# Feed-forward trip split on the Scalar and Vector engines, and the synchronisation of the final output tiles

A Trainium2 kernel in raw Bass, reviewed for correctness before it was run.

## The reference

~~~python
import jax
import jax.numpy as jnp
from jax import lax
import numpy as np
D_MODEL = 1024
BATCH = 1
SEQ = 128
DEPTH = 2
DEC_BATCH = 1
DEC_SEQ = 512
PAST_LEN = 128
GRID_W = 64
HEAD_DIM = 64
N_RET_HEADS = 8
N_NA_HEADS = 8
RET_WIDTH = N_RET_HEADS * HEAD_DIM
NA_WIDTH = N_NA_HEADS * HEAD_DIM
MIX_WIDTH = RET_WIDTH + NA_WIDTH
IN_WIDTH = 4 * RET_WIDTH + 3 * NA_WIDTH
D_FF = 2816
CONV_W = 3
CHUNK = 128
NA_KH_MAX = 8
NA_KW = 16
NA_QB = 16
NA_KB = 2 * NA_KW
ATTN_QBLOCK = 128
ROPE_BASE = 10000.0
EPS = 1e-6
NEG_INF = -1e9
kernel_name = "hymba_retention_natten_prefix_dit"
def _rmsnorm(x, g):
    xf = x.astype(jnp.float32)
    y = xf * lax.rsqrt(jnp.mean(xf * xf, axis=-1, keepdims=True) + EPS)
    return (y * g.astype(jnp.float32)).astype(x.dtype)
def _modulation(cond, ada_w, ada_b):
    m = jax.nn.silu(cond) @ ada_w + ada_b
    return jnp.split(m[:, None, :], 6, axis=-1)
def _split_proj(h, w_in):
    B, T, _ = h.shape
    p = h @ w_in
    cuts = [RET_WIDTH, 2 * RET_WIDTH, 3 * RET_WIDTH, 4 * RET_WIDTH,
            4 * RET_WIDTH + NA_WIDTH, 4 * RET_WIDTH + 2 * NA_WIDTH]
    rq, rk, rv, rg, nq, nk, nv = jnp.split(p, cuts, axis=-1)
    hr = lambda a: a.reshape(B, T, N_RET_HEADS, HEAD_DIM)
    hn = lambda a: a.reshape(B, T, N_NA_HEADS, HEAD_DIM)
    return hr(rq), hr(rk), hr(rv), rg, hn(nq), hn(nk), hn(nv)
def _rotate(x, pos):
    d = x.shape[-1]
    inv = jnp.power(ROPE_BASE, -jnp.arange(0, d, 2, dtype=jnp.float32) / d)
    ang = pos[:, None] * inv[None, :]
    cos = jnp.cos(ang)[None, :, None, :]
    sin = jnp.sin(ang)[None, :, None, :]
    xf = x.astype(jnp.float32)
    x1, x2 = xf[..., : d // 2], xf[..., d // 2:]
    return jnp.concatenate([x1 * cos - x2 * sin, x1 * sin + x2 * cos], axis=-1).astype(x.dtype)
def _rope_2d(x):
    T = x.shape[1]
    pos = jnp.arange(T)
    rows = (pos // GRID_W).astype(jnp.float32)
    cols = (pos % GRID_W).astype(jnp.float32)
    half = x.shape[-1] // 2
    return jnp.concatenate([_rotate(x[..., :half], rows), _rotate(x[..., half:], cols)], axis=-1)
def _retention_scan(q, k, v, log_gamma, s0):
    B, T, H, Dh = q.shape
    nc = T // CHUNK
    lg = log_gamma.astype(jnp.float32)
    pos = jnp.arange(CHUNK, dtype=jnp.float32)
    diff = pos[:, None] - pos[None, :]
    decay_in = jnp.where(diff >= 0, jnp.exp(lg[:, None, None] * jnp.maximum(diff, 0.0)), 0.0)
    q_dec = jnp.exp(lg[None, :] * (pos[:, None] + 1.0))
    k_dec = jnp.exp(lg[None, :] * (CHUNK - 1.0 - pos[:, None]))
    c_dec = jnp.exp(lg * CHUNK)
    def to_chunks(a):
        return a.astype(jnp.float32).reshape(B, nc, CHUNK, H, Dh).transpose(1, 0, 2, 3, 4)
    def step(s, qkv):
        qc, kc, vc = qkv
        scores = jnp.einsum('bihd,bjhd->bhij', qc, kc) * decay_in[None]
        inner = jnp.einsum('bhij,bjhe->bihe', scores, vc)
        cross = jnp.einsum('bihd,bhde->bihe', qc, s) * q_dec[None, :, :, None]
        s_new = s * c_dec[None, :, None, None] + jnp.einsum(
            'bjhd,bjhe->bhde', kc * k_dec[None, :, :, None], vc)
        return s_new, inner + cross
    s_fin, out = lax.scan(step, s0.astype(jnp.float32), (to_chunks(q), to_chunks(k), to_chunks(v)))
    out = out.transpose(1, 0, 2, 3, 4).reshape(B, T, H, Dh)
    return out, s_fin
def _bi_retention(q, k, v, g, lg_f, lg_b, s_f0, s_b0):
    B, T = q.shape[0], q.shape[1]
    q = q * (HEAD_DIM ** -0.5)
    o_f, s_f = _retention_scan(q, k, v, lg_f, s_f0)
    o_b, s_b = _retention_scan(jnp.flip(q, 1), jnp.flip(k, 1), jnp.flip(v, 1), lg_b, s_b0)
    o = o_f + jnp.flip(o_b, 1)
    mu = jnp.mean(o, axis=-1, keepdims=True)
    var = jnp.mean(jnp.square(o - mu), axis=-1, keepdims=True)
    o = ((o - mu) * lax.rsqrt(var + EPS)).reshape(B, T, RET_WIDTH).astype(g.dtype)
    return o * jax.nn.silu(g), s_f, s_b
def _context_attention(q, k, v):
    B, N, H, Dh = q.shape
    nb = N // ATTN_QBLOCK
    qb = q.reshape(B, nb, ATTN_QBLOCK, H, Dh).transpose(1, 0, 2, 3, 4)
    scale = HEAD_DIM ** -0.5
    def blk(qi):
        s = jnp.einsum('bqhd,bkhd->bhqk', qi, k).astype(jnp.float32) * scale
        p = jax.nn.softmax(s, axis=-1)
        return jnp.einsum('bhqk,bkhd->bqhd', p.astype(v.dtype), v)
    out = lax.map(blk, qb)
    return out.transpose(1, 0, 2, 3, 4).reshape(B, N, H * Dh)
def _neighbourhood_attention(q, k, v, ctx_k, ctx_v, rpb):
    B, T, H, Dh = q.shape
    rows = T // GRID_W
    kh = min(NA_KH_MAX, rows)
    ncb = GRID_W // NA_QB
    r = np.arange(rows)
    rs = np.clip(r - kh // 2, 0, rows - kh)
    row_idx = rs[:, None] + np.arange(kh)[None, :]
    dr_idx = row_idx - r[:, None] + NA_KH_MAX - 1
    jb = np.arange(ncb)
    kb = np.clip(jb * NA_QB - NA_KW // 2, 0, GRID_W - NA_KB)
    col_idx = kb[:, None] + np.arange(NA_KB)[None, :]
    qcol = jb[:, None] * NA_QB + np.arange(NA_QB)[None, :]
    cs = np.clip(qcol - NA_KW // 2, 0, GRID_W - NA_KW)
    col_ok = (col_idx[:, None, :] >= cs[:, :, None]) & (col_idx[:, None, :] < cs[:, :, None] + NA_KW)
    dc_idx = np.clip(col_idx[:, None, :] - qcol[:, :, None] + NA_KW - 1, 0, 2 * NA_KW - 2)
    L = kh * NA_KB
    scale = HEAD_DIM ** -0.5
    k_grid = k.reshape(B, rows, GRID_W, H, Dh)
    v_grid = v.reshape(B, rows, GRID_W, H, Dh)
    q_rows = q.reshape(B, rows, ncb, NA_QB, H, Dh).transpose(1, 0, 2, 3, 4, 5)
    rpb_f = rpb.astype(jnp.float32)
    def gather_rows(grid, ridx):
        g = grid[:, ridx][:, :, col_idx]
        return g.transpose(0, 2, 1, 3, 4, 5).reshape(B, ncb, L, H, Dh)
    def row_block(args):
        qr, ridx, dri = args
        kr = gather_rows(k_grid, ridx)
        vr = gather_rows(v_grid, ridx)
        bias = rpb_f[:, dri[None, None, :, None], dc_idx[:, :, None, :]]
        bias = jnp.where(col_ok[None, :, :, None, :], bias, NEG_INF).reshape(H, ncb, NA_QB, L)
        s_loc = jnp.einsum('bjqhd,bjlhd->bhjql', qr, kr).astype(jnp.float32) * scale + bias[None]
        s_ctx = jnp.einsum('bjqhd,bnhd->bhjqn', qr, ctx_k).astype(jnp.float32) * scale
        p = jax.nn.softmax(jnp.concatenate([s_loc, s_ctx], axis=-1), axis=-1)
        o = jnp.einsum('bhjql,bjlhd->bjqhd', p[..., :L].astype(vr.dtype), vr)
        o = o + jnp.einsum('bhjqn,bnhd->bjqhd', p[..., L:].astype(ctx_v.dtype), ctx_v)
        return o
    out = lax.map(row_block, (q_rows, jnp.asarray(row_idx, jnp.int32), jnp.asarray(dr_idx, jnp.int32)))
    return out.transpose(1, 0, 2, 3, 4, 5).reshape(B, T, H * Dh)
def _conv_ffn(h, w_up, conv_w, conv_b, w_down):
    T = h.shape[1]
    u = h @ w_up
    pad = CONV_W // 2
    up = jnp.pad(u, ((0, 0), (pad, pad), (0, 0)))
    u = sum(up[:, i:i + T] * conv_w[i] for i in range(CONV_W)) + conv_b
    a, gate = jnp.split(u, 2, axis=-1)
    return (jax.nn.silu(gate) * a) @ w_down
def _context_mixer(parts, lg_f, lg_b):
    rq, rk, rv, rg, nq, nk, nv = parts
    B = rq.shape[0]
    z = jnp.zeros((B, N_RET_HEADS, HEAD_DIM, HEAD_DIM), jnp.float32)
    ret, s_f, s_b = _bi_retention(rq, rk, rv, rg, lg_f, lg_b, z, z)
    na = _context_attention(nq, nk, nv)
    return jnp.concatenate([ret, na], axis=-1), (nk, nv, s_f, s_b)
def _latent_mixer(parts, lg_f, lg_b, rpb, ctx_k, ctx_v, s_f0, s_b0):
    rq, rk, rv, rg, nq, nk, nv = parts
    rq = _rope_2d(rq)
    rk = _rope_2d(rk)
    ret, _, _ = _bi_retention(rq, rk, rv, rg, lg_f, lg_b, s_f0, s_b0)
    na = _neighbourhood_attention(nq, nk, nv, ctx_k, ctx_v, rpb)
    return jnp.concatenate([ret, na], axis=-1), None
def _layer(x, cond, mixer, ada_w, ada_b, g_pre_mix, g_post_mix, g_pre_ffn, g_post_ffn,
           w_in, w_out, w_up, conv_w, conv_b, w_down):
    sh1, sc1, ga1, sh2, sc2, ga2 = _modulation(cond, ada_w, ada_b)
    h = _rmsnorm(x, g_pre_mix) * (1.0 + sc1) + sh1
    mixed, side = mixer(_split_proj(h, w_in))
    x = x + ga1 * _rmsnorm(mixed @ w_out, g_post_mix)
    h = _rmsnorm(x, g_pre_ffn) * (1.0 + sc2) + sh2
    x = x + ga2 * _rmsnorm(_conv_ffn(h, w_up, conv_w, conv_b, w_down), g_post_ffn)
    return x, side
def setup_inputs(seed: int = 0) -> dict:
    key = jax.random.key(seed)
    ks = jax.random.split(key, 24)
    f32 = jnp.float32
    def nrm(k, shape, scale):
        return scale * jax.random.normal(k, shape, f32)
    decay_base = jnp.log(jnp.power(2.0, 5.0 + jnp.arange(N_RET_HEADS, dtype=f32)) - 1.0)
    return {
        'x_prompt': nrm(ks[0], (BATCH, SEQ, D_MODEL), 1.0),
        'x_sample': nrm(ks[1], (DEC_BATCH, DEC_SEQ, D_MODEL), 1.0),
        'c': nrm(ks[2], (DEC_BATCH, D_MODEL), 1.0),
        'cache_na_k': nrm(ks[3], (DEC_BATCH, DEPTH, PAST_LEN, N_NA_HEADS, HEAD_DIM), 1.0),
        'cache_na_v': nrm(ks[4], (DEC_BATCH, DEPTH, PAST_LEN, N_NA_HEADS, HEAD_DIM), 1.0),
        'state_ret_fwd': nrm(ks[5], (DEC_BATCH, DEPTH, N_RET_HEADS, HEAD_DIM, HEAD_DIM), 0.5),
        'state_ret_bwd': nrm(ks[6], (DEC_BATCH, DEPTH, N_RET_HEADS, HEAD_DIM, HEAD_DIM), 0.5),
        'c_ctx': nrm(ks[7], (D_MODEL,), 1.0),
        'ada_w': nrm(ks[8], (DEPTH, D_MODEL, 6 * D_MODEL), 0.5 * D_MODEL ** -0.5),
        'ada_b': nrm(ks[9], (DEPTH, 6 * D_MODEL), 0.02),
        'g_pre_mix': 1.0 + nrm(ks[10], (DEPTH, D_MODEL), 0.05),
        'g_post_mix': 1.0 + nrm(ks[11], (DEPTH, D_MODEL), 0.05),
        'g_pre_ffn': 1.0 + nrm(ks[12], (DEPTH, D_MODEL), 0.05),
        'g_post_ffn': 1.0 + nrm(ks[13], (DEPTH, D_MODEL), 0.05),
        'w_in': nrm(ks[14], (DEPTH, D_MODEL, IN_WIDTH), D_MODEL ** -0.5),
        'ret_decay_fwd': decay_base + nrm(ks[15], (DEPTH, N_RET_HEADS), 0.1),
        'ret_decay_bwd': decay_base + nrm(ks[16], (DEPTH, N_RET_HEADS), 0.1),
        'na_rpb': nrm(ks[17], (DEPTH, N_NA_HEADS, 2 * NA_KH_MAX - 1, 2 * NA_KW - 1), 0.5),
        'w_out': nrm(ks[18], (DEPTH, MIX_WIDTH, D_MODEL), MIX_WIDTH ** -0.5),
        'w_up': nrm(ks[19], (DEPTH, D_MODEL, 2 * D_FF), D_MODEL ** -0.5),
        'conv_w': nrm(ks[20], (DEPTH, CONV_W, 2 * D_FF), CONV_W ** -0.5),
        'conv_b': nrm(ks[21], (DEPTH, 2 * D_FF), 0.02),
        'w_down': nrm(ks[22], (DEPTH, D_FF, D_MODEL), D_FF ** -0.5),
    }
def reference(x_prompt, x_sample, c, cache_na_k, cache_na_v, state_ret_fwd, state_ret_bwd, c_ctx,
              ada_w, ada_b, g_pre_mix, g_post_mix, g_pre_ffn, g_post_ffn, w_in,
              ret_decay_fwd, ret_decay_bwd, na_rpb, w_out, w_up, conv_w, conv_b, w_down):
    y_p = x_prompt
    ks_, vs_, sfs_, sbs_ = [], [], [], []
    for l in range(DEPTH):
        lg_f = jax.nn.log_sigmoid(ret_decay_fwd[l].astype(jnp.float32))
        lg_b = jax.nn.log_sigmoid(ret_decay_bwd[l].astype(jnp.float32))
        mixer = lambda parts, lg_f=lg_f, lg_b=lg_b: _context_mixer(parts, lg_f, lg_b)
        y_p, (k_l, v_l, sf_l, sb_l) = _layer(
            y_p, c_ctx[None, :], mixer, ada_w[l], ada_b[l], g_pre_mix[l], g_post_mix[l],
            g_pre_ffn[l], g_post_ffn[l], w_in[l], w_out[l], w_up[l], conv_w[l], conv_b[l], w_down[l])
        ks_.append(k_l)
        vs_.append(v_l)
        sfs_.append(sf_l.astype(x_prompt.dtype))
        sbs_.append(sb_l.astype(x_prompt.dtype))
    y_s = x_sample
    for l in range(DEPTH):
        lg_f = jax.nn.log_sigmoid(ret_decay_fwd[l].astype(jnp.float32))
        lg_b = jax.nn.log_sigmoid(ret_decay_bwd[l].astype(jnp.float32))
        mixer = (lambda parts, lg_f=lg_f, lg_b=lg_b, rpb=na_rpb[l], ck=cache_na_k[:, l], cv=cache_na_v[:, l],
                 sf0=state_ret_fwd[:, l], sb0=state_ret_bwd[:, l]:
                 _latent_mixer(parts, lg_f, lg_b, rpb, ck, cv, sf0, sb0))
        y_s, _ = _layer(
            y_s, c, mixer, ada_w[l], ada_b[l], g_pre_mix[l], g_post_mix[l],
            g_pre_ffn[l], g_post_ffn[l], w_in[l], w_out[l], w_up[l], conv_w[l], conv_b[l], w_down[l])
    new_na_k = jnp.stack(ks_, axis=1)
    new_na_v = jnp.stack(vs_, axis=1)
    new_ret_fwd = jnp.stack(sfs_, axis=1)
    new_ret_bwd = jnp.stack(sbs_, axis=1)
    return (y_p, y_s, new_na_k, new_na_v, new_ret_fwd, new_ret_bwd)
_drawn_inputs = setup_inputs
def setup_inputs(seed=0):
    import zlib
    import numpy as np
    out = dict(_drawn_inputs(seed))
    spreads = {}
    factors = {'state_ret_fwd': 8.0, 'state_ret_bwd': 8.0, 'conv_b': 5.187}
    for name, (base, spread) in spreads.items():
        noise = np.random.default_rng([zlib.crc32(name.encode()), seed]).standard_normal(out[name].shape)
        drawn = base * np.exp(spread * noise) if base else spread * noise
        out[name] = jnp.asarray(drawn.astype(out[name].dtype))
    for name, factor in factors.items():
        out[name] = (out[name] * factor).astype(out[name].dtype)
    return out
~~~

## The kernel before

This version passed the check below.

Parts that the change does not touch are left out, as marked.

~~~python
from contextlib import ExitStack
import numpy as np
import concourse.bass as bass
from concourse import mybir
F32 = mybir.dt.float32
F32R = mybir.dt.float32r
ACT = mybir.ActivationFunctionType
ALU = mybir.AluOpType
AX = mybir.AxisListType
P = 128
D = 1024
DEPTH = 2
CTX = 128
LAT = 512
TOK = CTX + LAT
NT = TOK // P
TH = 2 * P
GAP = 2
TZ = TOK + 2 * GAP
MZ = TOK + GAP
HZ = TZ // 2
N0 = 3 * P + GAP
KV = 4
GRID_W = 64
ROWS = LAT // GRID_W
DH = 64
H = 8
HP = H // 2
F = 2816
KD = D // P
KF = F // P
W = 512
NB_IN = 7
W_IN_COL = [0, 1, 2, 3, 6, 5, 4]
B_TOK = 5
EPS = 1e-6
NEG = -1e9
BIG = 3.0e38
SCALE = DH ** -0.5
CB = 16
CG = 8
NG = GRID_W // CG
NQB = GRID_W // CB
NC = NT - 1
SLOTS = 4
ADA = 6 * KD
ADA_FIRST = 2 * KD
ADA_MIX = 5 * KD
G_IN = NB_IN * 4
G_OUT = 2 * 4
G_UP = 2 * KF
G_ONE = 4
PAIR0 = G_ONE // 2
NSP = KF - PAIR0
PROD = 7
KT_KEPT = KF - 4
DOWN_KT = [[(2 * i, 2 * i + 1) for i in range(10)] + [(20,), (21,)],
           [(20,), (21,), (18, 19)] + [(2 * i, 2 * i + 1) for i in range(9)]]
G_HALF = len(DOWN_KT[0])
G_DOWN = 2 * G_HALF
GW = G_IN + G_OUT + G_ONE + G_DOWN
GS = ADA + G_IN + G_OUT + G_UP + G_DOWN
ROUNDS = GS // SLOTS
# ... lines 64 to 66 left out
HALF_K = KD // 2
LEAD_COLS = [(8, 0, 9, 1, 10, 2, 11, 3), (12, 4, 13, 5, 14, 6, 15, 7)]
LEAD_PE = (0, 1, 2, 4, 5)
LEAD_DVE = (8, 9, 10, 11, 3, 12, 13, 14, 6, 15, 7)
S_UP0 = G_IN + G_OUT + ADA - ADA_FIRST
S_DOWN0 = S_UP0 + G_UP
S_HALF = (G_DOWN + ADA_FIRST) // 2
assert GS % SLOTS == 0 and GW % SLOTS == 0 and S_HALF % SLOTS == 0 and S_DOWN0 + 2 * S_HALF == GS
assert S_UP0 % SLOTS == 0 and W_UP0 % SLOTS == 0
ORDER = ("wwww" "wwww" "waawaaww" "waawaawaawaa" "wwwwaa" "wwawaawaaaa" "wwaawaawwaawww" "waawaawaw")
W_POS = [i for i, kind in enumerate(ORDER) if kind == "w"]
A_POS = [i for i, kind in enumerate(ORDER) if kind == "a"]
# ... lines 79 to 91 left out
C_TAP, C_CB, C_AB, C_GM, C_GF, C_PM, C_PF = 0, 132, 176, 224, 232, 240, 248
NPAR = 256
GROUPS = HP + 1
PAIRS = [(g, i) for g in range(GROUPS) for i in range(NQB)]
NPU = len(PAIRS)
NMASK = 10 * CG
BIAS_Z = 3 * CG * ROWS
BIAS_W = 2 * BIAS_Z + 2 * P + 4 * CG * ROWS
VARIANTS = [(0, 3, 0), (BIAS_Z + P, 4, 3), (BIAS_W - BIAS_Z, 3, 7)]
# ... lines 101 to 118 left out
def build(nc, t):
    with ExitStack() as ctx:
        def sem(name):
            return ctx.enter_context(nc.semaphore(name))
        def sb(name, shape, dt=F32, stack=ctx):
            return stack.enter_context(nc.sbuf_tensor(name, shape, dt))
# ... lines 125 to 230 left out
        bank = [ctx.enter_context(nc.psum_tensor(f"bank{i}", [P, 512], F32)) for i in range(8)]
        PER, PRIME, LEAD = {}, {}, {}
# ... lines 233 to 266 left out
        norm_x = counted("norm_x", 2 * NT)
        norm_tp = counted("norm_tp", 2 * NT, 0, NT)
        norm_mod = counted("norm_mod", 2 * NT)
        norm_mod2 = counted("norm_mod2", 2 * NT)
        norm_hi = counted("norm_hi", 2 * NT, 0, NT)
        norm_lo = counted("norm_lo", 2 * NT, 0, NT)
        in_done = counted("in_done", B_TOK * (NT - 1))
        rope_part = counted("rope_part", 2 * 4 * 3)
        rope_done = counted("rope_done", 2 * NT)
        in_copied = counted("in_copied", 3 * NT)
        qk_tp = counted("qk_tp", 2 * NT)
        qk_T = counted("qk_T", 2 * NT)
        kq_T = counted("kq_T", 2 * HP)
        kd_done = counted("kd_done", 8)
        dt_lin = counted("dt_lin", 3)
        dt_exp = counted("dt_exp", 1)
        dt_done = counted("dt_done", 1)
        qexp_done = counted("qexp_done", 1)
        qf_done = counted("qf_done", NC)
        inc_mm = counted("inc_mm", NC - 1)
        sst_mul = counted("sst_mul", NC - 1)
        sst_done = counted("sst_done", NC - 1)
        ret_s = counted("ret_s", 2 * NT)
        ret_p = counted("ret_p", 2 * NT)
        ret_o = counted("ret_o", NT)
        ret_c = counted("ret_c", NC)
        ret_t = counted("ret_t", NC)
        st_mm = counted("st_mm", 1)
        st_done = counted("st_done", 1)
        gn_read = counted("gn_read", NT)
        gn_sum = counted("gn_sum", 2 * NT)
        gn_step = counted("gn_step", 3 * NT)
        gn_sq = counted("gn_sq", NT)
        gn_std = counted("gn_std", NT)
        ret_done = counted("ret_done", NT)
        bias_done = counted("bias_done", HP)
        mix_tp = counted("mix_tp", NT + GROUPS)
        mix_hi = counted("mix_hi", NT + GROUPS)
        mix_lo = counted("mix_lo", NT + GROUPS)
        na_s = counted("na_s", 2 * NPU)
        na_m = counted("na_m", 2 * NPU)
        na_e = counted("na_e", 2 * NPU)
        na_t = counted("na_t", 2 * NPU)
        na_p = counted("na_p", NPU)
        na_q = counted("na_q", NPU)
        na_av = counted("na_av", NPU)
        na_r = counted("na_r", GROUPS)
        na_c = counted("na_c", GROUPS)
        na_n = counted("na_n", GROUPS)
        gates_out = counted("gates_out", 16 * 4)
        gates_in = counted("gates_in", 16 * 5)
        y_done = counted("y_done", 4 * (NT - 1))
        y_sq = counted("y_sq", 4 * NT)
        y_copied = counted("y_copied", 2 * NT)
        y_base = counted("y_base", 2)
        post_std = counted("post_std", 2 * NT)
        post_rstd = counted("post_rstd", 2 * NT)
        post_y = counted("post_y", 2 * NT)
        x_half = sem("x_half")
        x_done = counted("x_done", 2 * NT, 2 * NT)
        tap_mid = counted("tap_mid", G_UP)
        tap_left = counted("tap_left", 2 * G_UP)
        conv_done = counted("conv_done", G_UP, 4)
        silu_done = counted("silu_done", KF)
        m_done = counted("m_done", KF, 2)
        mhi_done = counted("mhi_done", KF + KT_KEPT)
        mlo_done = counted("mlo_done", KF + KT_KEPT)
        gap_done = counted("gap_done", 1)
        pad_done = counted("pad_done", 1)
        s_sum_done = counted("s_sum_done", 4)
        s_hi_done = counted("s_hi_done", 4)
        s_lo_done = counted("s_lo_done", 4)
        t1_done = counted("t1_done", NSP)
        t2_done = counted("t2_done", NSP)
        t3_done = counted("t3_done", NSP)
        t4_done = counted("t4_done", NSP)
        blk_hi = counted("blk_hi", PROD * NSP)
        blk_lo = counted("blk_lo", 5 * NSP)
        blk_mm = counted("blk_mm", PROD * NSP)
        u1_done = counted("u1_done", NSP)
        c_sum = counted("c_sum", 5 * NSP)
        u4_done = counted("u4_done", NSP)
        c11_done = counted("c11_done", NSP)
        primed = sem("primed")
        gates = nc.dram_tensor("gates", [DEPTH, 2, 2, D], F32, kind="Internal").ap()
        na_v = nc.dram_tensor("na_v", [DEPTH, TOK, W], F32, kind="Internal").ap()
        block = ctx.enter_context(nc.Block())
        def at(s_, layer, n):
            return layer * PER[s_] + (n + PRIME[s_] + LEAD[s_])
        def full(s, layer):
            return raw_full[s % SLOTS], at(raw_full[s % SLOTS], layer, 16 * (s // SLOTS + 1))
        def freed(s, layer):
            return raw_free[s % SLOTS], at(raw_free[s % SLOTS], layer, s // SLOTS + 1)
        def stream_of(g):
            if g < W_OUT0:
                return stream_in(g // 4, g % 4)
            if g < W_UP0:
                return stream_out(g - W_OUT0)
            return g - W_UP0 + S_UP0 if g < W_DOWN0 else stream_down(g - W_DOWN0)
        halves = [(DH * (h % 2), h // 2) for h in range(H)]
        IN_BANKS = [(0, 4, 1, 5, 2), (3, 6, 0, 4, 1), (5, 2, 3, 6, 0), (5, 4, 6, 7, 0), (5, 4, 6, 7, 0)]
        DOWN_BANKS = IN_BANKS[0]
        def in_bank(b, tt):
            return IN_BANKS[b][tt]
        def qk_bank(b, tt):
            return in_bank(b, 3) if tt % 2 else 7
        qk_blocks = [0, 1]
        MIX_TILES = (1, 2, 3, 4, 0)
        MIX_BANKS = [7, 3, 7, 7, 7]
        KQ_BANKS = [(4, 5), (6, 7), (0, 1), (2, 3), (4, 5), (0, 1), (2, 3), (6, 7)]
        NA_S = [(0, 1), (2, 3)]
        NA_T = (4, 5)
        NA_O = (6, 7)
        RET_BANKS = (1, 2)
        RET_OUT = 3
        INC_BANKS = [1, 2, 3]
        ST_BANK = 3
        out_bank = [[0, 1, 2, 3, 4], [5, 6, 7, 4, 5]]
        FFN_TP = [(0, 1), (2, 3), (6, 7), (6, 7), (4, 5)]
        UP_BANKS = [(0, 4, 1, 5), (2, 6, 3, 7)]
        EARLY = 2
        def nth(i, e):
            return 2 * i + (e - PAIR0)
        def column_banks(i, e, g):
            a_, b_, c_, d_ = UP_BANKS[e]
            if i is None:
                return ((a_, b_), (c_, d_))[g] + (N0,)
            return ((b_, a_), (c_, d_))[g] + (HZ,)
        def pair_of(i, e):
            return e if i is None else 2 * i + e
        def after(i, e):
            return (i, 1) if e == 0 else (i + 1, 0)
        def spare(e):
            return m[:, KF - 1, 0:W] if e else t2_even[:]
        def block_source(n, e):
            a_, g_ = raw[:, 2 * e, :], raw[:, 2 * e + 1, :]
            return (a_[:, 0:W], spare(e), a_[:, 0:W], g_[:, 0:W], a_[:, W:2 * W], spare(e), g_[:, W:2 * W])[n]
        def block_of(w_, n):
            return w_[:, n // 2, n % 2 * W:(n % 2 + 1) * W]
        def pair_full(slot, i, layer):
            return raw_full[slot], at(raw_full[slot], layer, 16 * i + 16 * (S_UP0 // 4 + 1))
        def pair_freed(slot, i, layer):
            return raw_free[slot], at(raw_free[slot], layer, i + (S_UP0 // 4 + 1))
        def h_part(r, k):
            return h_all[:, HP * k:HP * (k + 1), HZ * r:HZ * (r + 1)]
        LEAD_TP = (3, 6)
        LEAD_ADA = 7
        MOD_DVE = [(0, 0), (0, 1), (1, 0), (1, 2), (1, 4)]
        MOD_ACT = [(0, 2), (0, 3), (0, 4), (1, 1), (1, 3)]
        def tp_banks(w, tt):
            return FFN_TP[tt] if w else ((3, 6, 7)[2 * tt % 3], (3, 6, 7)[(2 * tt + 1) % 3])
        @block.sync
        def _(sp_):
            def column(h, i):
                before = LEAD_COLS[0][i]
                if h and before in LEAD_PE:
                    sp_.wait_ge(lead_pe, LEAD_PE.index(before) + 1)
                elif h:
                    sp_.wait_ge(ada_part, LEAD_DVE.index(before) + 1)
                    sp_.wait_ge(lead_dve, LEAD_DVE.index(before) + 1)
                sp_.dma_start(lead[:, i, :], t["lead"][KD * h + i]).then_inc(lead_full[i], 16)
            def weight(g):
                sp_.wait_ge(raw_free[g], 1)
                sp_.dma_start(raw[:, g, :], t["stream"][g, 0:1, :, :].rearrange("o p n -> p (o n)")).then_inc(raw_full[g], 16)
            def tokens(tt):
                src = t["xs"][(tt - 1) * P:tt * P, :] if tt else t["xp"]
                sp_.dma_start(x[:, tt, :], src).then_inc(x_in[tt], 16)
            def stream(layer, first, last):
                with sp_.Fori(first, last) as r:
                    rnd = sp_.snap(r + layer * ROUNDS) if layer else r
                    for s in range(SLOTS):
                        src = t["stream"][s, bass.ds(rnd, 1), :, :].rearrange("o p n -> p (o n)")
                        sp_.wait_ge(raw_free[s], rnd + 1)
                        sp_.dma_start(raw[:, s, :], src).then_inc(raw_full[s], 16)
            sp_.dma_start(cond_row[0:P:32, :], t["cond"].rearrange("o (r n) -> (o r) n", r=4)).then_inc(cond_in, 16)
            sp_.dma_start(cond_T[:], t["cond_T"]).then_inc(cond_T_in, 16)
            for i in range(4):
                column(0, i)
            tokens(0)
            sp_.dma_start(ident[:], t["ident"]).then_inc(ident_in, 16)
            for i in range(4, KD):
                column(0, i)
            sp_.wait_ge(primed, 1)
            tokens(1)
            weight(0)
            sp_.dma_start(par[:], t["par"]).then_inc(gains_in, 16)
            weight(1)
            tokens(2)
            column(1, 0)
            column(1, 1)
            tokens(3)
            column(1, 2)
            column(1, 3)
            tokens(4)
            for i in range(4, KD):
                column(1, i)
            weight(2)
            weight(3)
            for dst, src in [(rope[:], t["rope"]), (dist[:], t["dist"]), (qpos[:], t["qpos"]),
                             (kpos[:], t["kpos"]), (masks[:], t["masks"])]:
                sp_.dma_start(dst, src).then_inc(const_in, 16)
            for layer in range(DEPTH):
                lay = slice(layer, layer + 1)
                for dst, src in [(dec[:, 0, :], t["dec_f"][lay].to_broadcast([P, H])),
                                 (dec[:, 1, :], t["dec_b"][lay].to_broadcast([P, H])),
                                 (st0[:], t["st0"][lay].rearrange("o p n -> p (o n)")),
                                 (ctx_kT[:], t["ctx_kT"][lay].rearrange("o p n -> p (o n)")),
                                 (ctx_v[:, :, 0:DH], t["ctx_v"][lay].rearrange("o p h d -> (o p) h d"))]:
                    sp_.dma_start(dst, src).then_inc(par_in, 16)
                stream(layer, 0 if layer else 1, ROUNDS)
            for tt in range(NT):
                dst = t["yp"] if tt == 0 else t["ys"][(tt - 1) * P:tt * P, :]
                sp_.wait_ge(x_half, tt + 1)
                sp_.dma_start(dst[:, 0:W], x[:, tt, 0:W]).then_inc(y_out, 16)
                sp_.wait_ge(x_done, at(x_done, DEPTH - 1, NT + tt + 1))
                sp_.dma_start(dst[:, W:D], x[:, tt, W:D]).then_inc(y_out, 16)
            sp_.wait_ge(y_out, 16 * 2 * NT)
            sp_.wait_ge(kv_out, 16 * 3 * DEPTH)
        MOD_PRE, MOD_ALL = 2, 5
        LG_ABS, LG_ALL = 2, 20
        @block.gpsimd
        def _(pool):
            for n, (s_, k) in enumerate((s_, k) for s_, k in PRIME.items() if k):
                pool.memset(prime[:, n:n + 1], 0.0).then_inc(s_, k)
            pool.memset(ones[:], 1.0).then_inc(ones_done, 1)
            for c0 in (P, MZ):
                pool.memset(aT_hi[:, :, c0:c0 + GAP].bitcast(F32), 0.0)
            pool.memset(eps[:], EPS).then_inc(primed, 1)
            def exponents(dst, d):
                return pool.tensor_tensor(
                    dst, dist[:, d, :].unsqueeze(1).unsqueeze(1).to_broadcast([P, 2, HP, P]),
                    lg[:, d, :].rearrange("p (i e) -> p e i", e=2).unsqueeze(3).to_broadcast([P, 2, HP, P]), ALU.mult)
            for layer in range(DEPTH):
                def decayed(dst, tt, d):
                    return pool.tensor_tensor(dst, tm[:, tt, :].rearrange("p (h d) -> p h d", h=H),
                                              kdec[:, d, :].unsqueeze(2).to_broadcast([P, H, DH]), ALU.mult)
                if layer:
                    pool.wait_ge(w_used, at(w_used, layer - 1, GW))
                pool.memset(aT_lo[:, :, MZ:TZ].bitcast(F32), 0.0)
                pool.memset(aT_lo[:, :, P:P + GAP].bitcast(F32), 0.0).then_inc(gap_done, 1)
                pool.wait_ge(kdec_done, at(kdec_done, layer, 1))
# ... lines 508 to 583 left out
        def tile_done(b, tt, layer):
            if tt < NT - 1:
                return in_done, at(in_done, layer, (NT - 1) * b + tt + 1)
            return w_used, at(w_used, layer, 4 * b + 4)
        def half_done(w, n, tt, layer):
            if tt < NT - 1:
                return y_done, at(y_done, layer, (NT - 1) * (2 * w + n) + tt + 1)
# ... lines 591 to 622 left out
        def _(act):
# ... lines 624 to 737 left out
            def tile_squares(w, n, tt, layer):
                b = DOWN_BANKS[tt] if w else out_bank[n][tt]
                i = 2 * NT * w + NT * n + tt
                act.wait_ge(*half_done(w, n, tt, layer))
                act.activation((sq_ffn if w else sq)[:, 0:W], bank[b][:], ACT.Square,
                               accum_out=ssq[:, n, tt:tt + 1]).then_inc(y_sq, 1)
                act.wait_ge(y_sq, at(y_sq, layer, i + 1))
                if n == 1:
                    act.wait_ge(y_base, at(y_base, layer, w + 1))
# ... lines 747 to 904 left out
            for layer in range(DEPTH):
# ... lines 906 to 1088 left out
                gate_silu(None, 1)
                with act.Fori(1, EARLY) as i:
                    for e in range(2):
                        column_mid(i, e, 0)
# ... lines 1093 to 1097 left out
                        gate_silu(i, e)
                with act.Fori(EARLY, NSP // 2) as i:
                    for e in range(2):
                        column_mid(i, e, 0)
# ... lines 1102 to 1154 left out
        def _(dve):
# ... lines 1156 to 1215 left out
            def decays(layer):
                n = LG_ABS
                lg_in = dec[:].rearrange("p a h -> p (a h)")
                T = [lgt[:, i, :] for i in range(4)]
# ... lines 1220 to 1291 left out
                i_.then_inc(qf_done, 1)
            def chunk_state(s, layer):
                if s == 1:
                    dve.wait_ge(kdec_done, at(kdec_done, layer, 1))
                else:
                    dve.wait_ge(sst_done, at(sst_done, layer, s - 1))
                parts = [(slice(0, DH), s - 1, s), (slice(DH, P), NC - s, NC - 1 - s)]
                for rows, old, new in parts:
                    src = st0[rows] if s == 1 else sst[rows, old]
                    i_ = dve.tensor_tensor(sst[rows, new], src, cdec[rows].unsqueeze(2).to_broadcast([DH, H, DH]), ALU.mult)
                i_.then_inc(sst_mul, 1)
                dve.wait_ge(sst_mul, at(sst_mul, layer, s))
                dve.wait_ge(inc_mm, at(inc_mm, layer, s))
                for rows, old, new in parts:
                    i_ = dve.tensor_tensor(sst[rows, new], bank[INC_BANKS[s - 1]][rows, :].rearrange("p (h e) -> p h e", h=H),
                                           sst[rows, new], ALU.add)
                i_.then_inc(sst_done, 1)
            def weigh_scores(c, layer):
                for e in range(2):
                    dve.wait_ge(ret_s, at(ret_s, layer, 2 * c + e + 1))
                    if c == 0:
                        dve.wait_ge(dt_done, at(dt_done, layer, 1))
                    if c >= 2:
                        dve.wait_ge(ret_o, at(ret_o, layer, c - 1))
                    dve.tensor_tensor(pr[:, c % 2, e], blk(bank[RET_BANKS[e]][:]), dtab[:, e],
                                      ALU.mult).then_inc(ret_p, 1)
            def retention_block(layer):
                split_lo(16, layer)
                chunk_state(1, layer)
                split_lo(17, layer)
                decay_queries(0, layer)
                chunk_state(2, layer)
                split_lo(18, layer)
                chunk_state(3, layer)
                weigh_scores(0, layer)
                decay_queries(1, layer)
                split_lo(19, layer)
                weigh_scores(1, layer)
            def retention(layer):
                ada(ADA_FIRST + 12, layer)
                ada(ADA_FIRST + 13, layer)
                for c in range(3):
                    split_lo(20 + c, layer)
                    centre(c, layer)
                    weigh_scores(c + 2, layer)
                    if c < 2:
                        decay_queries(c + 2, layer)
                    if c:
                        ada(ADA_FIRST + 13 + c, layer)
                ada(ADA_FIRST + 16, layer)
                split_lo(23, layer)
                ada(ADA_FIRST + 17, layer)
                centre(3, layer)
                for col in range(ADA_FIRST + 18, ADA_FIRST + 21):
                    ada(col, layer)
                centre(NC, layer)
                group_sums(layer)
                split_lo(24, layer)
            def centre(i, layer):
                tt = (i + 1) % NT
                dve.wait_ge(*((ret_t, at(ret_t, layer, i + 1)) if i < NC else (ret_o, at(ret_o, layer, NT))))
                o = bank[RET_OUT][:].rearrange("p (h d) -> p h d", h=H)
                dve.tensor_reduce(gn[:, 0, tt, :], o, AX.X, ALU.add).then_inc(gn_sum, 1)
                dve.wait_ge(gn_sum, at(gn_sum, layer, 2 * i + 1))
                dve.tensor_scalar(gn[:, 1, tt, :], gn[:, 0, tt, :], -1.0 / DH, None, ALU.mult).then_inc(gn_sum, 1)
                dve.wait_ge(gn_sum, at(gn_sum, layer, 2 * i + 2))
                dve.tensor_tensor(vt[:, tt], o, gn[:, 1, tt, :].unsqueeze(2).to_broadcast([P, H, DH]),
                                  ALU.add).then_inc(gn_read, 1)
            def mix_low(ns, layer):
                for n in ns:
                    dve.wait_ge(mix_hi, at(mix_hi, layer, n + 1))
                    dst = (slice(None), slice(0, HP), toks(MIX_TILES[n]))
                    dve.tensor_tensor(aT_lo[dst], blk(bank[MIX_BANKS[n]][:]), aT_hi[dst].bitcast(F32),
                                      ALU.subtract).then_inc(mix_lo, 1)
            def na_weigh(i, layer):
                g, jb = PAIRS[i]
                if g < HP and jb == 0:
                    dve.wait_ge(bias_done, at(bias_done, layer, g + 1))
                dve.wait_ge(na_s, at(na_s, layer, 2 * i + 2))
                if i >= 2:
                    dve.wait_ge(na_t, at(na_t, layer, 2 * i - 2))
                for e in range(2):
                    src, n = bank[NA_S[i % 2][e]], width_of(PAIRS[i])
                    if g == HP:
                        dve.tensor_reduce(nmax[:, i % 2, e:e + 1], src[:, 0:P], AX.X, ALU.max,
                                          negate=True).then_inc(na_m, 1)
                    else:
                        c0 = keys_of(jb)[0]
                        dve.tensor_tensor_reduce(sp[:, i % 2, e, 0:n], src[:, 0:n], bias[:, 2 * g + e, c0:c0 + n],
                                                 -1.0, BIG, ALU.add, ALU.min, nmax[:, i % 2, e:e + 1]).then_inc(na_m, 1)
            def copy_transposed(u, layer):
                n = P * len(spans_of(PAIRS[u]))
                dve.wait_ge(na_t, at(na_t, layer, 2 * u + 2))
                if u >= 2:
                    dve.wait_ge(na_av, at(na_av, layer, u - 1))
                dve.tensor_copy(pt[:, u % 2, 1, 0:n], bank[NA_T[1]][:, 0:n]).then_inc(na_q, 1)
            def group_sums(layer):
                for i in range(NT):
                    tt = (i + 1) % NT
                    dve.wait_ge(gn_sq, at(gn_sq, layer, i + 1))
                    dve.tensor_reduce(gn[:, 2, tt, :], tm[:, tt, :].rearrange("p (h d) -> p h d", h=H), AX.X,
                                      ALU.add).then_inc(gn_step, 1)
            def group_norm(layer):
                for i in range(NT):
                    tt = (i + 1) % NT
                    n = NT + 2 * i
                    dve.wait_ge(gn_std, at(gn_std, layer, i + 1))
                    dve.reciprocal(gn[:, 3, tt, :], gn[:, 3, tt, :]).then_inc(gn_step, 1)
                    dve.wait_ge(gn_step, at(gn_step, layer, n + 1))
                    x3 = vt[:, tt]
                    dve.tensor_tensor(x3, x3, gn[:, 3, tt, :].unsqueeze(2).to_broadcast([P, H, DH]),
                                      ALU.mult).then_inc(gn_step, 1)
                    dve.wait_ge(gn_step, at(gn_step, layer, n + 2))
                    dve.tensor_tensor(sg[:, tt, :], vt[:, tt].rearrange("p h d -> p (h d)"), sg[:, tt, :], ALU.mult).then_inc(ret_done, 1)
            def last_tile(tt, layer):
                i = NT + tt
                if tt == 0:
                    dve.wait_ge(gates_in, at(gates_in, layer, 80))
                else:
                    dve.wait_ge(x_done, at(x_done, layer, i))
                dve.wait_ge(y_sq, at(y_sq, layer, 3 * NT + tt + 1))
                dve.tensor_tensor(zt[:], bank[DOWN_BANKS[tt]][:], gb_ffn[:, 0 if tt == 0 else 1, :], ALU.mult).then_inc(post_y, 1)
                dve.wait_ge(post_std, at(post_std, layer, i + 1))
                dve.reciprocal(rstd[:, tt:tt + 1], std[:, tt:tt + 1]).then_inc(post_rstd, 1)
                dve.wait_ge(post_rstd, at(post_rstd, layer, i + 1))
                dve.scalar_tensor_tensor(x[:, tt, 0:W], y_ffn[:, tt, :], rstd[:, tt:tt + 1], x[:, tt, 0:W],
                                         ALU.mult, ALU.add).then_inc(x_half, 1)
                dve.wait_ge(post_y, at(post_y, layer, i + 1))
                dve.scalar_tensor_tensor(x[:, tt, W:D], zt[:], rstd[:, tt:tt + 1], x[:, tt, W:D],
                                         ALU.mult, ALU.add).then_inc(x_done, 1)
            def post_tile(w, tt, layer):
                y = y_ffn if w else y_mix
                if w and tt == 0:
                    dve.wait_ge(gates_in, at(gates_in, layer, 80))
                c, i = (0 if tt == 0 else 1), NT * w + tt
                dve.wait_ge(post_std, at(post_std, layer, i + 1))
                dve.reciprocal(rstd[:, tt:tt + 1], std[:, tt:tt + 1]).then_inc(post_rstd, 1)
                dve.wait_ge(post_rstd, at(post_rstd, layer, i + 1))
                if tt:
                    dve.wait_ge(x_done, at(x_done, layer, i))
                src = bank[DOWN_BANKS[tt] if w else out_bank[1][tt]][:]
                dve.scalar_tensor_tensor(x[:, tt, 0:W], y[:, tt, :], rstd[:, tt:tt + 1], x[:, tt, 0:W],
                                         ALU.mult, ALU.add)
                dve.scalar_tensor_tensor(zt[:], src, rstd[:, tt:tt + 1], gb_ffn[:, c, :] if w else gb_mix[:, c, W:D],
                                         ALU.mult, ALU.mult).then_inc(post_y, 1)
                dve.wait_ge(post_y, at(post_y, layer, i + 1))
                dve.tensor_tensor(x[:, tt, W:D], x[:, tt, W:D], zt[:], ALU.add).then_inc(x_done, 1)
            def turn_ffn(layer):
                def weight(c):
                    split_lo(W_UP0 + c, layer)
                def root(tt):
                    row_scale(1, tt, layer)
                def mod_(tt):
                    modulate(1, tt, layer)
                post_tile(0, 0, layer)
                root(0)
                post_tile(0, 1, layer)
                root(1)
                mod_(0)
                post_tile(0, 2, layer)
                mod_(1)
                root(2)
                low(1, 0, layer)
                low(1, 1, layer)
                mod_(2)
                weight(0)
                low(1, 2, layer)
                weight(1)
                post_tile(0, 3, layer)
                post_tile(0, 4, layer)
                root(3)
                weight(2)
                weight(3)
                root(4)
                mod_(3)
                dve.wait_ge(norm_mod2, at(norm_mod2, layer, NT + 3))
                dve.tensor_tensor(s_sum[:, 0], h_part(0, 0), h_part(0, 1), ALU.add).then_inc(s_sum_done, 1)
                low(1, 3, layer)
                mod_(4)
                dve.wait_ge(norm_mod, at(norm_mod, layer, 2 * NT))
                dve.wait_ge(s_sum_done, at(s_sum_done, layer, 1))
                dve.tensor_tensor(s_sum[:, 1], s_sum[:, 0], h_part(1, 0), ALU.subtract).then_inc(s_sum_done, 1)
                low(1, 4, layer)
            def turn_mix(layer):
                def root(tt):
                    row_scale(0, tt, layer + 1)
                def mod_(tt):
                    modulate(0, tt, layer + 1)
                def lo(tt):
                    low(0, tt, layer + 1)
                def weight(q):
                    split_lo(q, layer + 1)
                mod_pre(layer + 1)
                weight(0)
                weight(1)
                post_tile(1, 0, layer)
                post_tile(1, 1, layer)
                root(0)
                post_tile(1, 2, layer)
                root(1)
                mod_(0)
                lo(0)
                weight(2)
                weight(3)
                root(2)
                mod_(1)
                lo(1)
                mod_(2)
                post_tile(1, 3, layer)
                lo(2)
                root(3)
                post_tile(1, 4, layer)
                mod_(3)
                lo(3)
                root(4)
                mod_(4)
                rotate(0, (0,), layer + 1)
                lo(4)
            def first_half(w, layer):
                y, gb = (y_ffn, gb_ffn) if w else (y_mix, gb_mix)
                dve.wait_ge(gates_in, at(gates_in, layer, 48 if w else 16))
                for tt in range(NT):
                    dve.wait_ge(y_sq, at(y_sq, layer, 2 * NT * w + tt + 1))
                    dve.tensor_tensor(y[:, tt, :], bank[DOWN_BANKS[tt] if w else tt][:], gb[:, 1 if tt else 0, 0:W], ALU.mult).then_inc(y_copied, 1)
                dve.wait_ge(y_sq, at(y_sq, layer, 2 * NT * w + NT))
                dve.tensor_scalar(base[:], ssq[:, 0, :], 1.0 / D, EPS, ALU.mult, ALU.add).then_inc(y_base, 1)
            dve.wait_ge(primed, 1)
            def lead_products(n):
                col = LEAD_DVE[n]
                h = 1 if col in LEAD_COLS[1] else 0
                i = LEAD_COLS[h].index(col)
                dve.wait_ge(lead_full[i], 16 * (h + 1))
                if n:
                    dve.wait_ge(ada_part, n)
                dve.wait_ge(cond_silu, 3)
                dve.tensor_tensor_reduce(ada_sq[:], lead[:, i, :], cond[:, 0, :], 1.0, 0.0, ALU.mult, ALU.add,
                                         mod[:, col, 0:1]).then_inc(ada_part, 1)
                dve.wait_ge(cond_silu, 5)
                dve.tensor_tensor_reduce(lead[:, i, :], lead[:, i, :], cond[:, 1, :], 1.0, 0.0, ALU.mult, ALU.add,
                                         mod[:, col, 1:2]).then_inc(lead_dve, 1)
            def lead_mod(h):
# ... lines 1533 to 1606 left out
            for layer in range(DEPTH):
# ... lines 1608 to 1774 left out
                for n in range(2, 6):
                    block_low(n, 1, 1)
                with dve.Fori(1, EARLY) as i:
                    for e in range(2):
                        gate_early(i, e)
# ... lines 1780 to 1792 left out
                        block_low(5, i + 1, e)
                with dve.Fori(EARLY, NSP // 2) as i:
                    for e in range(2):
                        gate_early(i, e)
# ... lines 1797 to 1857 left out
        def _(pe):
# ... lines 1859 to 1862 left out
            def norm_transposes(w, tt, layer):
                i = NT * w + tt
                pe.wait_ge(norm_x, at(norm_x, layer, i + 1))
                for half, b in enumerate(tp_banks(w, tt)):
# ... lines 1867 to 1870 left out
                    elif tt < 2:
                        pe.wait_ge(y_copied, at(y_copied, layer, 2 * tt + half + 1))
                        pe.wait_ge(y_sq, at(y_sq, layer, 2 * tt + half + 1))
                    elif tt == 2:
                        pe.wait_ge(x_done, at(x_done, layer, 3))
# ... lines 1876 to 2168 left out
            def second_half(tt, qs, layer):
                tok = toks(tt)
                if tt == 3 and qs[0] == 0:
                    pe.wait_ge(y_copied, at(y_copied, layer, NT))
                    pe.wait_ge(y_sq, at(y_sq, layer, NT))
                if tt == 4 and qs[0] == 0:
                    pe.wait_ge(x_done, at(x_done, layer, 1))
# ... lines 2176 to 2237 left out
            for layer in range(DEPTH):
# ... lines 2239 to 2366 left out
                for n in range(2):
# ... lines 2368 to 2388 left out
                    for i in range(G_HALF - by_tile):
                        down_ready(i)
                        for tt in range(NT):
                            if i == 0 and n == 0:
                                pe.wait_ge(conv_done, at(conv_done, layer, G_UP - 3 + DOWN_BANKS[tt] % 4))
                            if i == 0:
                                pe.wait_ge(y_copied, at(y_copied, layer, NT * n + (tt + 1)))
                                pe.wait_ge(y_sq, at(y_sq, layer, NT * n + (NT + tt + 1)))
                            down_tile(i, tt)
                        if i == 0 and n == 0:
# ... lines 2399 to 2409 left out
def bind(nc, arrays, outs):
    a = {n: nc.dram_tensor("in_" + n, v.shape, mybir.dt.from_np(v.dtype), kind="ExternalInput").ap() for n, v in arrays.items()}
    for n, shape in outs.items():
        a[n] = nc.dram_tensor("out_" + n, shape, F32, kind="ExternalOutput").ap()
# ... lines 2414 to 2492 left out
OUTS = {"yp": (CTX, D), "ys": (LAT, D), "nk": (DEPTH, P, W), "nv": (DEPTH, P, W), "st": (DEPTH, P, H * DH)}
# ... lines 2494 to 2506 left out
~~~

## The change

The change tunes two stretches of the feed-forward phase. Raising `EARLY` from 2 to 9 makes eight of the nine rolled trips of the up-projection loop use the early instruction order on the Scalar and Vector engines, leaving one trip for the late order. In `last_tile`, the gate product `zt = bank * gb_ffn` needs only the finished matmul and not the sum of squares. It therefore waits on `half_done(1, 1, tt, layer)` and runs beside the Scalar engine's squares, which shortens the tail of the last layer.

~~~diff
--- before.py
+++ after.py
@@ -383,9 +383,9 @@
         ST_BANK = 3
         out_bank = [[0, 1, 2, 3, 4], [5, 6, 7, 4, 5]]
         FFN_TP = [(0, 1), (2, 3), (6, 7), (6, 7), (4, 5)]
         UP_BANKS = [(0, 4, 1, 5), (2, 6, 3, 7)]
-        EARLY = 2
+        EARLY = 9
         def nth(i, e):
             return 2 * i + (e - PAIR0)
         def column_banks(i, e, g):
             a_, b_, c_, d_ = UP_BANKS[e]
@@ -1408,9 +1408,9 @@
                 if tt == 0:
                     dve.wait_ge(gates_in, at(gates_in, layer, 80))
                 else:
                     dve.wait_ge(x_done, at(x_done, layer, i))
-                dve.wait_ge(y_sq, at(y_sq, layer, 3 * NT + tt + 1))
+                dve.wait_ge(*half_done(1, 1, tt, layer))
                 dve.tensor_tensor(zt[:], bank[DOWN_BANKS[tt]][:], gb_ffn[:, 0 if tt == 0 else 1, :], ALU.mult).then_inc(post_y, 1)
                 dve.wait_ge(post_std, at(post_std, layer, i + 1))
                 dve.reciprocal(rstd[:, tt:tt + 1], std[:, tt:tt + 1]).then_inc(post_rstd, 1)
                 dve.wait_ge(post_rstd, at(post_rstd, layer, i + 1))
~~~

## The check

The check is the build for the chip, then a run in the instruction-level simulator with its race detector on. The run must end, and the outputs must be finite and agree with the reference within bounds. The ways it can end:

A. it passes
B. a data race: two accesses to the same memory (SBUF, PSUM or DRAM) that nothing orders, a PSUM bank conflict among them
C. a semaphore race: a wait that different increments can meet, or an increment or clear that is not ordered with a wait and can change what the wait sees
D. deadlock or hang: instructions wait on each other for ever, whether the build finds the cycle, the simulator stops, or the run times out
E. NaN or inf turns up in an output or on the way
F. wrong values: finite, but they differ from the reference by more than the check allows
G. a read of memory that was never written or still holds another tile's data, or an access out of bounds
H. the build refuses the kernel: no space, an operand or instruction that the hardware rules do not allow, or a check of the builder such as low-precision accumulation
I. the chip stops the program with an error

## The review, before the run

**Last-tile PSUM reads (least trusted).** `last_tile` reads `bank[DOWN_BANKS[tt]]` on the Vector engine into `zt`. The same bank is read on the Scalar engine by `tile_squares(1, 1, tt, layer)`: `act.activation((sq_ffn if w else sq)[:, 0:W], bank[b][:], ACT.Square, ...)` with `b = DOWN_BANKS[tt]`. Its own increment index is `i = 2*NT*1 + NT*1 + tt`, so it raises `y_sq` to 3·NT+tt+1.

The removed wait was `y_sq` at exactly 3·NT+tt+1, so the Vector read used to start after the Scalar read had completed. The new wait is `half_done(1, 1, tt, layer)`, the very wait `tile_squares` opens with. Both engines are now released by the same PE increment.

The other waits do not restore the order:
- `gates_in` at 80 (tile 0) says nothing about this tile's square.
- `x_done` at NT+tt (tiles 1 to 4) covers only the previous tile.
- `post_std`, which does follow the square, is waited on only after the `zt` product has been issued.

With NT = 5, tile 0 makes it concrete. Both instructions read bank 0, all 128 partitions, 512 fp32 columns. By the Vector engine page's cycle table, the Scalar read takes about (172+512)/1.2 ≈ 570 ns and the Vector read about (120+512)/0.96 ≈ 658 ns. If both engines are waiting when PE finishes, they overlap almost completely. Neither writes the bank, but the Trainium skill's PSUM page says two engines on one bank and quadrant collide, Scalar read against Vector read included.

The rest of the kernel keeps this rule. `first_half` waits on `y_sq` before reading the bank, and `post_tile` waits on `post_std` first. `first_half` even repeats the wait at `2 * NT * w + NT` after its loop. In `second_half` PE waits on both `y_copied` and `y_sq` before reusing a bank, although the first now implies the second. This suggests the two reads once ran independently and were later serialised on purpose.

**EARLY.** NSP = 22 − 2 = 20, so the trips are 1 to 9. They used to split as `Fori(1, 2)` and `Fori(2, 10)`; now they split as `Fori(1, 9)` and `Fori(9, 10)`. Both ranges are non-empty, and both engines switch at the same trip. The visible `block_low(5, i+1, e)` in the early Vector loop reaches at most i+1 = 9, still a valid trip. The visible per-layer counts (`blk_hi`, `blk_lo`, `c_sum`, `silu_done`) do not depend on `EARLY`. The loop bodies are mostly hidden. An early body that lacked a wait needed only in later trips would be a second hazard, but nothing shown supports that.

**Semaphore values.** `half_done` is defined at build scope and is usable from the Vector block. For tt < 4 the value is `at(y_done, layer, 4*3+tt+1)`, at most 16 = `4 * (NT - 1)`. For tt = 4 it is whatever `tile_squares` already uses. PE does not depend on this Vector wait, so no cycle appears.

**Buffers.**
- `zt`: the previous tile's reader increments `x_done`, which tiles 1 to 4 wait on. Tile 0 waits on `gates_in` at 80, and the Scalar engine loads the last of those gates only after it has waited for the mixer's last `x_done`. Safe.
- `rstd`: still gated by `post_std` and `post_rstd`. Safe.
- `gb_ffn`: `gates_in` at 80, unchanged. Safe.
- `y_ffn` and `x_half`: untouched. The output DMA still waits on `x_half` and `x_done`.
- PE against the Vector read: the matmul is complete before either reader starts. Safe.

**Numerics and build.** Arithmetic, shapes and dtypes of the edited product are unchanged, and no new uninitialised read appears. If the simulator did not object to two reads of one bank, the values would be right, which is the main path to a pass.

Chances: A 0.14, B 0.77, C 0.01, D 0.03, E 0.01, F 0.02, G 0.005, H 0.005, I 0.01.

Forecast: B

## The result

The version failed with a data race.

~~~text
PsumBankConflict: PSUM bank conflict (core 0): Activation READ(bank0) and the earlier DVE READ(bank0) both use PSUM bank 0, partitions 0-31, and nothing orders them: the earlier instruction is DVE instruction #2276 and engine Activation is only synchronized with DVE instructions through #2275. Two engines may not access one 2048-byte PSUM bank within the same 32-partition quadrant at the same time, reads included and whether or not their bytes overlap (here partitions 0-127 on DVE and 0-127 on Activation): the bank is one single-ported RAM per partition and the hardware does not arbitrate. On trn2 the NEFF runs to completion and NRT reports TRAINIUM_NC_ERROR_TYPE_PSUM_COLLISION (NRT_EXEC_COMPLETED_WITH_ERR, code 1004), a colliding read can return corrupted data and a colliding Activation or DVE write is mostly dropped; measured for every pairing of a PE write, an Activation read or write and a DVE read or write in one block, clean across quadrants and across banks. Order the two with a semaphore wait, or put them on different banks. (neuron-cc's scheduler fences such pairs, in a pass concourse does not run; Tile serializes the accesses to each PSUM bank.)
Prior Instruction I-6401 : DVE TensorTensor wait:S[y_done]>=29 out=[dt.float32@zt_set:[[512, 128], [1, 512]]] in=[dt.float32@bank0_set:[[512, 128], [1, 512]], dt.float32@gb_ffn_set:[[1024, 128], [1, 512]]] op=AluOpType.mult  update:S[post_y]++1
Current Instruction I-3154 : ACT Activation wait:S[y_done]>=29 out=[dt.float32@sq_ffn_set:[[512, 128], [1, 512]], dt.float32@ssq_set+5:[[10, 128], [1, 1]]] in=[dt.float32@bank0_set:[[512, 128], [1, 512]], 0, 1, 0] func=ActivationFunctionType.Square  update:S[y_sq]++1
~~~

## The repair

A later version passed the same check. Against the failing version:

~~~diff
--- before.py
+++ after.py
@@ -1403,19 +1403,19 @@
                                       ALU.mult).then_inc(gn_step, 1)
                     dve.wait_ge(gn_step, at(gn_step, layer, n + 2))
                     dve.tensor_tensor(sg[:, tt, :], vt[:, tt].rearrange("p h d -> p (h d)"), sg[:, tt, :], ALU.mult).then_inc(ret_done, 1)
             def last_tile(tt, layer):
                 i = NT + tt
                 if tt == 0:
                     dve.wait_ge(gates_in, at(gates_in, layer, 80))
                 else:
                     dve.wait_ge(x_done, at(x_done, layer, i))
-                dve.wait_ge(*half_done(1, 1, tt, layer))
+                dve.wait_ge(y_sq, at(y_sq, layer, 3 * NT + tt + 1))
                 dve.tensor_tensor(zt[:], bank[DOWN_BANKS[tt]][:], gb_ffn[:, 0 if tt == 0 else 1, :], ALU.mult).then_inc(post_y, 1)
                 dve.wait_ge(post_std, at(post_std, layer, i + 1))
                 dve.reciprocal(rstd[:, tt:tt + 1], std[:, tt:tt + 1]).then_inc(post_rstd, 1)
                 dve.wait_ge(post_rstd, at(post_rstd, layer, i + 1))
                 dve.scalar_tensor_tensor(x[:, tt, 0:W], y_ffn[:, tt, :], rstd[:, tt:tt + 1], x[:, tt, 0:W],
                                          ALU.mult, ALU.add).then_inc(x_half, 1)
                 dve.wait_ge(post_y, at(post_y, layer, i + 1))
                 dve.scalar_tensor_tensor(x[:, tt, W:D], zt[:], rstd[:, tt:tt + 1], x[:, tt, W:D],
                                          ALU.mult, ALU.add).then_inc(x_done, 1)
~~~

## Why

The fault is one changed line in `last_tile`: `dve.wait_ge(*half_done(1, 1, tt, layer))`, which replaced a wait on `y_sq`. The next line on the Vector engine, `dve.tensor_tensor(zt[:], bank[DOWN_BANKS[tt]][:], ...)`, reads a PSUM bank. On the Scalar engine, `tile_squares` with `w = 1` and `n = 1` reads the same bank, because `b = DOWN_BANKS[tt] if w else out_bank[n][tt]`. It opens with `act.wait_ge(*half_done(w, n, tt, layer))`, so after the change both readers wait for the same event, the end of the matmuls for that tile and half.

The numbers in the message fit tile 0 of the second layer:
- `half_done(1, 1, 0, 1)` is `at(y_done, 1, (5 - 1) * (2 * 1 + 1) + 0 + 1)`, that is `n` = 13. `counted("y_done", 4 * (NT - 1))` gives 16 per layer, so the wait is 16 + 13 = 29. Both instructions in the message carry `wait:S[y_done]>=29`.
- `DOWN_BANKS = IN_BANKS[0]` starts with 0, hence bank 0 on both sides.
- The Square writes `ssq_set+5`, which is `ssq[:, 1, 0]` when each row of `ssq` holds two halves of five tiles.

PE raises `y_done` to 29 and both engines are free to read bank 0, partitions 0 to 127. The Vector engine's other waits before the product are `gates_in` at 80 for tile 0 and `x_done` for later tiles. Neither is raised by this tile's Square. The wait on `post_std` comes after the product. Nothing makes the Scalar engine wait for the product either. In the simulated run the Vector read came first, and the tool found that Activation was synchronised with Vector instructions only through #2275, one short of #2276.

The repair puts back `dve.wait_ge(y_sq, at(y_sq, layer, 3 * NT + tt + 1))`. The Square for tile tt has index `i = 2 * NT * w + NT * n + tt` = 15 + tt and raises `y_sq` to 16 + tt in its layer, which is exactly 3·NT + tt + 1. The increment is attached to the Square itself, so the Vector read starts only once the Square is complete. This cures the collision and does not merely silence the check. The matmul order is kept as well, since the Square itself waited on `half_done`. The price is the intended overlap of product and Square.

`EARLY = 9` has nothing to do with the failure. The repair leaves it in place and the repaired version passed.

The tool stopped at tile 0. The visible code shows no order for tiles 1 to 4 either, but no run reports them. Where `post_std` is raised is left out, and so is the rest of the Scalar sequence. Which increment ties Activation to Vector instruction #2275 is not settled.

## On a chip

Yes, it can do harm: the Trainium skill's page "PSUM — Partial Sum Buffer" reports that overlapping Scalar and Vector reads of one bank and quadrant raise `PSUM_COLLISION`, end with status 1004 and return mostly wrong data to the readers. The code releases both reads by the same increment, so overlap is likely whenever both engines are already waiting. No chip run of this kernel is shown.

## The review in hindsight

The forecast was right, and it named the failing pair. The deciding step was to set the new wait beside the reader on the other engine: "the very wait `tile_squares` opens with. Both engines are now released by the same PE increment." It then closed the other routes to an order, `gates_in`, `x_done` and the late `post_std`, and took tile 0 and bank 0 as its example, which the tool reported. It also did not let the fact that neither access writes the bank settle the matter.

At least two statements go further than the printed code. That `post_std` "does follow the square" rests on Scalar lines that are left out. That the reads were "later serialised on purpose" is a guess from doubled waits. Neither carried the verdict. The duration estimate was not needed, since the checker asks for an order and not for an overlap in time.

Its view of `EARLY`, that the trips stay 1 to 9 and the visible per-layer counts do not depend on the split, agrees with the repaired version passing with 9.

## What to carry to other kernels

When a wait is relaxed because the data it waited for is not needed, check what else it ordered. In PSUM, two readers on different engines of one bank and 32-partition quadrant need an order even though neither writes. List every engine that touches the bank after the matmul. If nothing orders two of them, as when both start from the same increment, one must wait for the other's completion or use another bank or quadrant.
